# A change to a kernel

A Trainium2 kernel in raw Bass. Each change is traced through the code before it is run; then its result is given, and at the end why.

## The inputs

From the reference program:

~~~python
D_MODEL = 1024
BATCH = 1
SEQ = 256
DEPTH = 1
CTX_LEN = 256
GRID_W = 64
D_RNN = 1024
RNN_HEADS = 4
RNN_HEAD_DIM = D_RNN // RNN_HEADS
CONV_W = 4
LRU_C = 8.0
D_POOL = 1024
POOL_WINDOWS = (2, 4, 8, 16)
POOL_GROUP = D_POOL // len(POOL_WINDOWS)
IN_COLS = 2 * D_RNN + D_POOL + 2 * D_MODEL
N_EXPERTS = 32
TOP_K = 4
D_FF = 1024
SWIGLU_LIMIT = 7.0
SWIGLU_ALPHA = 1.702
EPS = 1e-6
kernel_name = 'hybrid_rglru_pool_moe_block'
_drawn_inputs = setup_inputs
def setup_inputs(seed: int = 0) -> dict:
    key = jax.random.key(seed)
    ks = iter(jax.random.split(key, 40))
    f32 = jnp.float32
    L = DEPTH
    def nrm(shape, scale):
        return jax.random.normal(next(ks), shape, f32) * scale
    def gain(shape):
        return 1.0 + 0.05 * jax.random.normal(next(ks), shape, f32)
    u = jax.random.uniform(next(ks), (L, 2, D_RNN), f32, minval=0.9, maxval=0.999)
    a0 = u ** (1.0 / LRU_C)
    lam = jnp.log(a0) - jnp.log1p(-a0)
    return {
        'x': nrm((BATCH, SEQ, D_MODEL), 1.0),
        'c': nrm((BATCH, D_MODEL), 1.0),
        'ctx': nrm((BATCH, CTX_LEN, D_MODEL), 1.0),
        'c_ctx': nrm((D_MODEL,), 1.0),
        'w_mod': nrm((L, D_MODEL, 6 * D_MODEL), 0.5 * D_MODEL ** -0.5),
        'b_mod': nrm((L, 6 * D_MODEL), 0.02),
        'norm_pre_mix': gain((L, D_MODEL)),
        'norm_post_mix': gain((L, D_MODEL)),
        'norm_pre_ffn': gain((L, D_MODEL)),
        'norm_post_ffn': gain((L, D_MODEL)),
        'w_in': nrm((L, D_MODEL, IN_COLS), D_MODEL ** -0.5),
        'conv_w': nrm((L, CONV_W, D_RNN), CONV_W ** -0.5),
        'conv_b': nrm((L, D_RNN), 0.02),
        'lru_wa': nrm((L, 2, RNN_HEADS, RNN_HEAD_DIM, RNN_HEAD_DIM), RNN_HEAD_DIM ** -0.5),
        'lru_ba': nrm((L, 2, D_RNN), 0.02),
        'lru_wx': nrm((L, 2, RNN_HEADS, RNN_HEAD_DIM, RNN_HEAD_DIM), RNN_HEAD_DIM ** -0.5),
        'lru_bx': nrm((L, 2, D_RNN), 0.02),
        'lru_lambda': lam,
        'pool_w': nrm((L, len(POOL_WINDOWS), POOL_GROUP, POOL_GROUP), POOL_GROUP ** -0.5),
        'pool_scale': 1.0 + 0.1 * jax.random.normal(next(ks), (L, D_POOL), f32),
        'w_rnn_proj': nrm((L, D_RNN, D_MODEL), D_RNN ** -0.5),
        'w_pool_proj': nrm((L, D_POOL, D_MODEL), D_POOL ** -0.5),
        'w_out': nrm((L, D_MODEL, D_MODEL), D_MODEL ** -0.5),
        'router_w': nrm((L, D_MODEL, N_EXPERTS), D_MODEL ** -0.5),
        'router_b': nrm((L, N_EXPERTS), 0.01),
        'exp_w1': nrm((L, N_EXPERTS, D_MODEL, 2 * D_FF), D_MODEL ** -0.5),
        'exp_b1': nrm((L, N_EXPERTS, 2 * D_FF), 0.02),
        'exp_w2': nrm((L, N_EXPERTS, D_FF, D_MODEL), D_FF ** -0.5),
        'exp_b2': nrm((L, N_EXPERTS, D_MODEL), 0.02),
    }
def setup_inputs(seed=0):
    import zlib
    import numpy as np
    out = dict(_drawn_inputs(seed))
    spreads = {}
    factors = {'norm_post_ffn': 4.13, 'lru_ba': 8.0, 'lru_bx': 8.0, 'exp_b1': 8.0, 'exp_b2': 8.0}
    for name, (base, spread) in spreads.items():
        noise = np.random.default_rng([zlib.crc32(name.encode()), seed]).standard_normal(out[name].shape)
        drawn = base * np.exp(spread * noise) if base else spread * noise
        out[name] = __import__('jax').numpy.asarray(drawn.astype(out[name].dtype))
    for name, factor in factors.items():
        out[name] = (out[name] * factor).astype(out[name].dtype)
    return out
~~~

## The kernel

This version passes the check below. Parts that the changes do not touch are left out, as marked.

~~~python
from contextlib import ExitStack
import numpy as np
# ... lines 3 to 8 stand in the diff
ACT = mybir.ActivationFunctionType
AX = mybir.AxisListType
ds = bass.ds
P = 128
D = 1024
KT = D // P
SEQ = 256
CTX = 256
TOK = CTX + SEQ
TT = SEQ // P
HEADS = 4
ROW = 64
ROWS = SEQ // ROW
PAD = 8
PROW = ROW + 2 * PAD
CONV = 4
E = 32
TOPK = 4
SLOTS = 64
MORE = 16
FILL = (3, 1, 2)
# ... lines 30 to 43 left out
HALF = 512
# ... lines 45 to 68 left out
    plan += [("xr", j, "A") for j in range(4)]
    for s in range(2 * HEADS):
        plan += [("lru", s, None), ("xr", s + 4, "A") if s < 4 else ("xp", s - 4, "A")]
    for kind in ("gg", "mr", "mp"):
        plan += [(kind, c, "A") for c in range(4)]
    plan += [("pw", g, "A") for g in range(4)]
    plan += [("rs", n, "A") for n in range(6)]
    plan += [("pp", c, "V") for c in range(4)]
    plan += [("rp", c, "V") for c in range(4)]
    for t in range(TT):
        plan += [("vt", 2 * t, "A"), ("vt", 2 * t + 1, "A"), ("lg", t, "V"), ("rk", t, "V")]
    return plan
def build(nc, I, out):
    ctx = ExitStack()
    with ctx:
        def sb(name, shape, dt=F32):
            return ctx.enter_context(nc.sbuf_tensor(name, shape, dt))
        def sem(name):
            return ctx.enter_context(nc.semaphore(name))
        arena = sb("arena", [P, NSLOT * CW])
        def slot(n, w=CW):
# ... lines 90 to 95 stand in the diff
        hot = sb("hot", [P, 640])
        b2buf = sb("b2buf", [P, D])
        g2row = sb("g2row", [P, D])
        psum = [ctx.enter_context(nc.psum_tensor(f"bank{b}", [P, BANK], F32)) for b in range(8)]
        ident = sb("ident", [P, P])
        ones = sb("ones", [P, P])
        upper = sb("upper", [P, P])
        slotno = sb("slotno", [P, 512])
        ecol = sb("ecol", [P, 96])
        rcol = sb("rcol", [P, 96])
        jcol = sb("jcol", [P, 1])
        icnt = sb("icnt", [P, 4 * ROW])
        vstage = sb("vstage", [P, 2 * P])
        vecT = sb("vecT", [P, NVEC])
        modT = sb("modT", [P, 32])
        sT = sb("sT", [P, 32 * KT])
        small = sb("small", [P, 160])
# ... lines 113 to 120 stand in the diff
        tabE = sb("tabE", [1, ITEMS], I32)
        tabR = sb("tabR", [1, ITEMS], I32)
        more = sb("more", [1, 1], I32)
        rank = sb("rank", [P, TT * E])
        comb = sb("comb", [P, TT * E])
        xin = arena[:, XC * CW:(XC + 2) * CW].rearrange("p (t d) -> p t d", t=4)
        xc = arena[:, XC * CW:(XC + 2) * CW].rearrange("p (j t) -> p j t", j=KT)
        uT = arena[:, UT * CW:(UT + 2) * CW].rearrange("p (j t) -> p j t", j=KT)
        m1 = temps[:, 0:2048]
        m2 = slot(M2)
        ypT = temps[:, 2048:4096].rearrange("p (j t) -> p j t", j=KT)
        mgT = m1.rearrange("p (j t) -> p j t", j=KT)
        hT = vtokb[:, :].rearrange("p (j t) -> p j t", j=KT)
        gT = x1b[:, :].rearrange("p (j t) -> p j t", j=KT)
        x1 = x1b[:, :].rearrange("p (t d) -> p t d", t=TT)
        vtok = vtokb[:, :].rearrange("p (t d) -> p t d", t=TT)
        mG = temps[:, 2048:4096].rearrange("p (t d) -> p t d", t=TT)
        vT = temps[:, 0:2048].rearrange("p (j t) -> p j t", j=KT)
        scratch = slot(M2, D)
        modrow = [temps[:, g * 256:(g + 1) * 256] for g in range(2)]
        modw = [slot(n).rearrange("p (k n) -> p k n", k=4) for n in MOD_SLOTS]
        iotaI = nc.alloc_sbuf_tensor_at("iotaI", [P, 512], I32, offset=RB_at)
        acc = [slot(ACC), slot(ACC + 1)]
        row = {"g1": slot(ROWS_AT, D), "sc2": arena[:, ROWS_AT * CW + D:(ROWS_AT + 1) * CW], "sh2": b2buf[:, :], "g2": g2row[:, :]}
# ... lines 145 to 157 left out
        brow = {g: arena[:, TMP * CW + n * D:TMP * CW + (n + 1) * D] for n, g in enumerate(("g1", "sh2", "sc2", "g2"))}
        nrow = {g: arena[:, TMP * CW + (n + 4) * D:TMP * CW + (n + 5) * D] for n, g in enumerate(("g1", "sc2", "g2"))}
# ... lines 160 to 174 left out
        inc = RB[0:MORE, 864:896]
        combT = RB[0:E, 896:1152]
        posr = RB[0:MORE, 1152:1248].rearrange("p (r e) -> p r e", r=3)
        exc = RB[0:MORE, 1248:1280]
        look = RB[0:MORE, 192:384].rearrange("p (q n) -> p q n", q=2)
        tabf = RB[0:MORE, 384:386]
        turn = RB[0:MORE, 448:480]
        place = RB[0:MORE, 480:512]
        same = RB[0:MORE, 544:576]
        pick, away, back = (RB[0:MORE, 512 + n:513 + n] for n in range(3))
        ixu = sb("ixu", [P, 16], U32)
        b2s = b2buf[0:E, :]
        rank_v = rank[:, :].rearrange("p (t e) -> p t e", t=TT)
        comb_v = comb[:, :].rearrange("p (t e) -> p t e", t=TT)
        sel = hot[:, 0:128].rearrange("p (t c) -> p t c", t=TT)
        selw = hot[:, 128:384].rearrange("p (t c) -> p t c", t=TT)
        gt = hot[:, 384:640]
        xg = temps[:, 0:512].rearrange("p (h j c) -> p h j c", h=2, j=4)
        xgt = temps[:, 512:1024]
        actT = temps[:, 1024:1536].rearrange("p (h j c) -> p h j c", h=2, j=4)
        yS = temps[:, 1536:2048]
# ... lines 196 to 202 stand in the diff
        tokens_landed = [sem(f"tokens_landed{t}") for t in range(4)]
        xres_landed, b2_landed = sem("xres_landed"), sem("b2_landed")
        w_used = sem("w_used")
        mod_landed = [sem(f"mod_landed{n}") for n in range(8)]
        gm_landed = [sem(f"gm_landed{q}") for q in range(4)]
        mod_used, mod_turned, gm_done, uT_act, uT_dve = (
            sem(n) for n in ("mod_used", "mod_turned", "gm_done", "uT_act", "uT_dve"))
        modrow_ready, coef_read, wo_landed, wo_done = (
            sem(n) for n in ("modrow_ready", "coef_read", "wo_landed", "wo_done"))
        mout_ready = sem("mout_ready")
        cnt_done, cnt_read = sem("cnt_done"), sem("cnt_read")
        ct_done, ct_read = sem("ct_done"), sem("ct_read")
        brow_landed, rows_ready = sem("brow_landed"), sem("rows_ready")
        half_used, half_landed = sem("half_used"), sem("half_landed")
        tail_half = {c: sem(f"tail_half{c}") for c in (3, 5)}
# ... lines 218 to 223 stand in the diff
        consts_ready, pads_ready = sem("consts_ready"), sem("pads_ready")
        job_done = sem("job_done")
        read_act, read_dve = sem("read_act"), sem("read_dve")
        ssq_ready, rstd_var, rstd_root, tok_scaled = sem("ssq_ready"), sem("rstd_var"), sem("rstd_root"), sem("tok_scaled")
        silu_th, silu_ready = sem("silu_th"), sem("silu_ready")
        lam_abs, lam_exp, lru_consts = sem("lam_abs"), sem("lam_exp"), sem("lru_consts")
        mod_ready, rows_used = sem("mod_ready"), sem("rows_used")
        conv_done = sem("conv_done")
        gates_done, gates_read, coef_ready, lru_done = sem("gates_done"), sem("gates_read"), sem("coef_ready"), sem("lru_done")
        gelu_ready, yrnn_ready, pool_ready = sem("gelu_ready"), sem("yrnn_ready"), sem("pool_ready")
        merged_ready = sem("merged_ready")
        ssq2_ready, var2, root2, x1_ready, v_ready, ssq3_ready, var3, root3 = (
            sem(n) for n in ("ssq2_ready", "var2", "root2", "x1_ready", "v_ready", "ssq3_ready", "var3", "root3"))
        neg_max, exps_ready, mask_ready, comb_ready = (
            sem(n) for n in ("neg_max", "exps_ready", "mask_ready", "comb_ready"))
        table_ready, table_done, items_ready = sem("table_ready"), sem("table_done"), sem("items_ready")
        sel_ready, selw_ready, gather_done = sem("sel_ready"), sem("selw_ready"), sem("gather_done")
        glu_ready, sig_ready, act_ready = sem("glu_ready"), sem("sig_ready"), sem("act_ready")
        spread_done, gt_ready, y_ready, scatter_done = (
            sem(n) for n in ("spread_done", "gt_ready", "y_ready", "scatter_done"))
        ssq4_ready, var4, root4, out_ready = sem("ssq4_ready"), sem("var4"), sem("root4"), sem("out_ready")
        act_warm = sem("act_warm")
        act_chain, dve_chain, pool_chain, tail_chain = sem("act_chain"), sem("dve_chain"), sem("pool_chain"), sem("tail_chain")
# ... lines 247 to 265 left out
        w_in, w_mod = I["w_in"][0], I["w_mod"][0]
        chunks, chunk_no = [], {}
        for kind, n, _ in plan:
            c = None
            if kind == "xr" and n < 2:
                c = [(w_in[n * HALF:(n + 1) * HALF, 0:HALF].rearrange("(k p) n -> p k n", p=P), 0)]
            elif kind == "xr" and n >= 4 and n % 2 == 0:
                c = [(cols(w_in, n // 2), 0)]
            elif kind == "lru":
                h, d = n // 2, n % 2
                c = [(I[w][0, d, h].rearrange("(k p) n -> p k n", p=P), q * 512)
# ... lines 277 to 279 left out
            elif kind == "pw" and n == 0:
                c = [(I["pool_w"][0].rearrange("g (k p) n -> p g k n", p=P), 0)]
            elif kind in ("rp", "pp"):
                c = [(cols(I[{"rp": "w_rnn_proj", "pp": "w_pool_proj"}[kind]][0], n), 0)]
# ... lines 284 to 329 left out
        def four_rows(e, c):
            return I["exp_w1"][0, ds(e, 1), c // 2 * 512:(c // 2 + 1) * 512, :].rearrange("a (p r) n -> p (a r) n", r=4)
        def expert_src(e, c):
            if c < 4:
                return I["exp_w1"][0, ds(e, 1), c * 256:(c + 1) * 256, :].rearrange("a (p r) n -> p (a r) n", r=2)
            return I["exp_w2"][0, ds(e, 1), (c - 4) * 512:(c - 3) * 512, :].rearrange("a (p r) n -> p (a r) n", r=4)
        def load_vectors(eng, names):
            for name, n in names:
                src = I[name]
# ... lines 339 to 344 left out
        def xrows(src):
            return src.broadcast_to([P, src.shape[-1]])
        block = ctx.enter_context(nc.Block())
        @block.sync
        def _(sp):
# ... lines 350 to 376 left out
            def load_mod(g):
                for n in range(4):
                    r = slice(n * 256, (n + 1) * 256)
                    for w in range(2):
                        o = w * D + g * HALF
                        sp.dma_start(modw[2 * (2 * g + n // 2) + w][:, n % 2 * 2:n % 2 * 2 + 2, :],
                                     w_mod[r, o:o + HALF].rearrange("(k p) n -> p k n", p=P)).then_inc(mod_landed[4 * g + n], 16)
            for t in range(4):
                src = I["ctx" if t < 2 else "x"][0, t % 2 * P:(t % 2 + 1) * P, :]
                sp.dma_start(xin[:, t, :], src).then_inc(tokens_landed[t], 16)
            load_vectors(sp, (ROWS1 + ROWS2)[1::2])
            for n, parts in enumerate(chunks):
# ... lines 389 to 407 left out
                if n == chunk_no["rp", 0]:
                    sp.wait_ge(job_done, number["rs", 5] + 1)
                    sp.wait_ge(g2_part, 1)
                    for c in range(4):
                        sp.dma_start(wo_w[c], I["w_out"][0, c * 256:(c + 1) * 256, :].rearrange(
# ... lines 413 to 421 left out
            sp.dma_start(x1, I["x"][0].rearrange("(t p) d -> p t d", p=P)).then_inc(xres_landed, 16)
# ... lines 423 to 428 left out
            sp.dma_start(b2s, I["exp_b2"][0]).then_inc(b2_landed, 16)
# ... lines 430 to 447 left out
            with sp.Fori(NP - 1, last_item + 1) as i:
                e = sp.value_load(tabE[0:1, ds(i, 1)], min_val=0, max_val=E - 1)
                for c in range(CPI):
                    sp.wait_ge(w_used, (i - 1) * CPI + (c + 1))
                    load_last(e, c)
            for t in range(TT):
                for half in range(2):
                    r = slice(half * HALF, (half + 1) * HALF)
                    sp.wait_ge(out_ready, 2 * t + half + 1)
                    sp.dma_start(out[0, t * P:(t + 1) * P, r], x1[:, t, r]).then_inc(out_written, 16)
            sp.wait_ge(out_written, 16 * 2 * TT)
        @block.gpsimd
        def _(pool):
            g = nc.gpsimd
            chain = [0]
            def link(ins):
                chain[0] += 1
                ins.then_inc(pool_chain, 1)
                pool.wait_ge(pool_chain, chain[0])
            g.memset(ident[:, :], 0.0)
            g.memset(upper[:, :], 1.0)
            g.memset(sT[:, :], 0.0)
            link(g.memset(ones[:, :], 1.0))
            g.affine_select(out=ident[:, :], in_=ident[:, :], compare_op=ALU.not_equal, fill=1.0, base=0,
# ... lines 472 to 477 stand in the diff
            link(g.tensor_copy(ecol[:, :], iotaI[:, 0:96]))
            link(g.iota(iotaI[:, 0:96], pattern=[[1, 3], [0, 32]], base=1, channel_multiplier=0))
            link(g.tensor_copy(rcol[:, :], iotaI[:, 0:96]))
            link(g.iota(iotaI[:, 0:1], pattern=[[0, 1]], base=1, channel_multiplier=1))
            link(g.tensor_copy(jcol[:, :], iotaI[:, 0:1]))
            g.memset(xrp[:, :, :, 0:2], 0.0)
            g.memset(xrp[:, :, :, CP - 1:CP], 0.0).then_inc(consts_ready, 1)
# ... lines 485 to 494 stand in the diff
                if q in GM_AT[:n]:
                    pool.wait_ge(gm_done, max(m for m in range(n) if GM_AT[m] == q) + 1)
                pool.dma_start(slot(GM_SLOTS[q]), w_mod[k * P:(k + 1) * P, (h + 1) * CW:(h + 2) * CW]).then_inc(gm_landed[q], 16)
            for g_row, c in (("g1", 2), ("sh2", 3), ("sc2", 4), ("g2", 5)):
# ... lines 499 to 508 stand in the diff
                if i + 1 < FETCHED:
                    bias_rows_of(i + 1)
                else:
                    if i + 1 == FETCHED:
                        pool.wait_ge(items_ready, 1)
                    bias_rows_of(pool.value_load(tabE[0:1, i + 1:i + 2], min_val=0, max_val=E - 1))
            last_item = pool.value_load(more[0:1, 0:1], min_val=0, max_val=MORE - 1) + (NP - 1)
            with pool.Fori(FIXED, last_item) as i:
                pool.wait_ge(w_used, i * CPI + 1)
                bias_rows_of(pool.value_load(tabE[0:1, ds(i + 1, 1)], min_val=0, max_val=E - 1))
        @block.tensor
        def _(pe):
            mm = nc.tensor.matmul
            job = [0]
            def start_job(kind, n):
                m = job[0]
                if (kind, n) in TAIL_BANK:
                    if (kind, n) in BANK_AFTER:
                        pe.wait_ge(*read_of(*BANK_AFTER[kind, n]))
                    else:
                        pe.wait_ge(v_ready, 1)
                    return bank_of(kind, n)
                if m >= 4:
                    reader, count = read_at[m - 4]
                    pe.wait_ge(read_act if reader == "A" else read_dve, count)
                return psum[4 + m % 4]
            def end_job(ins):
                job[0] += 1
                ins.then_inc(job_done, 1)
            def arrive(kind, n):
                c = chunk_no[kind, n]
                pe.wait_ge(ring_landed[c % RING], landed[c])
                return chunk_of(kind, n)
            def wo(t, h, k0=0, k1=KT):
                for k in range(k0, k1):
                    last = mm(psum[2 * t + h][:, :], mgT[:, k, t * P:(t + 1) * P],
                              wo_w[k // 2][:, k % 2, h * HALF:(h + 1) * HALF], start=(k == 0), stop=(k == KT - 1))
                if k1 == KT:
                    last.then_inc(wo_done, 1)
            def fill(b, n, w=BANK):
# ... lines 549 to 555 stand in the diff
                bias_products()
# ... lines 557 to 564 stand in the diff
                for k in range(KT):
                    n = 2 * g + k // 4
                    if g == 0 and k == 6:
                        pe.wait_ge(consts_ready, 2)
                        fill(psum[3], 1, 256)
                    pe.wait_ge(mod_landed[4 * g + k // 2], 32)
                    for q in range(2):
                        for w in range(2):
                            c = 32 * (2 * q + w)
                            cols_q = modw[2 * n + w][:, k % 4, :].rearrange("p (j q n) -> p q j n", j=2, q=2)[:, q]
                            last = mm(psum[2 * g][c:c + 32, 0:256], sT[:, 32 * k:32 * k + 32], cols_q,
                                      start=(k == 0), stop=(k == KT - 1))
                    last.then_inc(mod_used, 1)
            def turn_mod(g):
                pe.wait_ge(modrow_ready, g + 1)
                for j in range(2):
                    last = nc.tensor.transpose(psum[2 * g + 1][:, j * P:(j + 1) * P], modrow[g][:, j * P:(j + 1) * P], ident[:, :])
                last.then_inc(mod_turned, 1)
            def xr_rows(j, k):
                pe.wait_ge(uT_act if k % 2 else uT_dve, k // 2 + 1)
                w = chunk_of("xr", k // 4).rearrange("p (k n) -> p k n", k=4)
                return mm(bank_of("xr", j)[:, :], w[:, k % 4, j * P:(j + 1) * P], uT[:, k, :], start=(k == 0), stop=(k == KT - 1))
            pe.wait_ge(consts_ready, 1)
            for kind, n, _ in plan:
                if kind == "lru":
# ... lines 590 to 597 left out
                    for q in range(2):
                        for j in range(2):
                            for k in range(2):
                                last = mm(psum[2 * q + j][:, :], w[:, q, k, j * P:(j + 1) * P],
# ... lines 602 to 635 left out
                if kind == "vec":
                    pe.wait_ge(vecs_landed, 16 * 13)
                    nc.tensor.transpose(b[:, 0:P], vstage[:, 0:P], ident[:, :])
                    end_job(nc.tensor.transpose(b[:, P:P + 64], vstage[0:64, P:2 * P], ident[0:64, 0:64]))
                elif kind == "xt":
                    t, q = n // 2, n % 2
                    for j in range(4):
                        k = 4 * q + j
                        last = nc.tensor.transpose(b[:, j * P:(j + 1) * P], xin[:, t, k * P:(k + 1) * P], ident[:, :])
                    end_job(last)
                elif kind == "xr":
                    w = arrive("xr", n - n % 2).rearrange("p (k n) -> p k n", k=KT)
                    j = n % 2
                    for k in range(KT):
                        last = mm(b[:, :], w[:, k, j * P:(j + 1) * P], uT[:, k, :], start=(k == 0), stop=(k == KT - 1))
                    end_job(last)
                elif kind in ("xp", "gg", "mr", "mp", "rp", "pp"):
                    if kind == "rp" and n == 0:
                        pe.wait_ge(yrnn_ready, 1)
                    if kind == "rp" and n == 3:
                        pe.wait_ge(gates_read, 2 * HEADS)
                        pe.wait_ge(sh2_ready, 1)
                        mm(psum[3][:, 0:E], ones[:, :], sh2sum, start=True, stop=True).then_inc(rb_summed, 1)
# ... lines 659 to 662 left out
                    for j in range(2):
                        for k in range(KT):
                            last = mm(b[:, j * SEQ:(j + 1) * SEQ], w[:, k, j * P:(j + 1) * P], src[:, k, :],
                                      start=(k == 0), stop=(k == KT - 1))
                    end_job(last)
                elif kind == "pw":
# ... lines 669 to 672 left out
                    for j in range(2):
                        for k in range(2):
                            last = mm(b[:, j * SEQ:(j + 1) * SEQ], w[:, n, k, j * P:(j + 1) * P],
                                      xpp[:, n, k * ROWS:(k + 1) * ROWS, PAD:PAD + ROW], start=(k == 0), stop=(k == 1))
                    end_job(last)
                elif kind == "rs":
                    pe.wait_ge(gm_done, 16)
                    end_job(mm(b[:, :], ones[:, :], acc[n // 4][:, n % 4 * HALF:(n % 4 + 1) * HALF], start=True, stop=True))
                elif kind == "vt":
# ... lines 682 to 699 left out
                    for j in range(4):
                        k = 4 * q + j
                        last = nc.tensor.transpose(b[:, j * P:(j + 1) * P], mG[:, t, k * P:(k + 1) * P], ident[:, :])
                    end_job(last)
                elif kind == "lg":
                    if n == 0:
                        wo(1, 1, 2, 6)
                        pe.wait_ge(late_landed, 16 * 6)
                    for k in range(KT):
                        if k % 4 == 0:
                            pe.wait_ge(*read_of("vt", 2 * n + k // 4))
                        last = mm(b[:, 0:E], vT[:, k, n * P:(n + 1) * P], rw[:, k * E:(k + 1) * E],
                                  start=(k == 0), stop=(k == KT - 1))
                    end_job(last)
                elif kind == "rk" and n == 0:
                    wo(1, 1, 6, KT)
                    pe.wait_ge(mask_ready, 1)
                    end_job(mm(b[:, 0:E], upper[:, :], mask[:, 0, :], start=True, stop=True))
                elif kind == "rk":
                    fill(b, FILL[2])
                    mm(b[:, 0:E], ones[:, :], mask[:, 0, :], start=True, stop=False)
                    pe.wait_ge(mask_ready, 2)
                    end_job(mm(b[:, 0:E], upper[:, :], mask[:, 1, :], start=False, stop=True))
                    mm(psum[2][:, 0:E], ones[:, :], mask[:, 0, :], start=True, stop=False)
                    mm(psum[2][:, 0:E], ones[:, :], mask[:, 1, :], start=False, stop=True).then_inc(cnt_done, 1)
            def turn_weights():
                pe.wait_ge(comb_ready, 1)
                pe.wait_ge(*read_of("vt", 2))
                for t in range(TT):
                    last = nc.tensor.transpose(psum[0][0:E, t * P:(t + 1) * P], comb_v[:, t, :], ident[:, :])
                last.then_inc(ct_done, 1)
            def first_gather():
                pe.wait_ge(v_ready, TT)
                pe.wait_ge(sel_ready, 1)
                for q in range(2):
                    r = slice(q * 256, (q + 1) * 256)
                    if q:
                        pe.wait_ge(cnt_read, 1)
                    for t in range(TT):
                        for h in range(2):
                            last = mm(psum[3 - q][h * SLOTS:(h + 1) * SLOTS, r], sel[:, t, :],
                                      vtok[:, t, h * HALF + q * 256:h * HALF + (q + 1) * 256], start=(t == 0), stop=(t == TT - 1))
                    last.then_inc(gather_half, 1)
            def first_turn(q):
# ... lines 744 to 746 left out
                for j in range(2 * q, 2 * q + 2):
                    last = nc.tensor.transpose(psum[1 + 6 * q][:, j * P:(j + 1) * P], xgt[:, q * 256 + j % 2:q * 256 + 256:2], ident[:, :])
                last.then_inc(xT_done, 1)
            def gather(n):
                pe.wait_ge(sel_ready, n + 1)
                b = psum[6]
                for t in range(TT):
                    for h in range(2):
                        last = mm(b[h * SLOTS:(h + 1) * SLOTS, :], sel[:, t, :], vtok[:, t, h * HALF:(h + 1) * HALF],
                                  start=(t == 0), stop=(t == TT - 1))
                last.then_inc(gather_done, 1)
            def turn_tokens(n):
                pe.wait_ge(xgt_ready, n + 2)
                b = psum[4]
                for j in range(4):
                    src = xgt[:, j:HALF:4] if by_four(n) else xgt[:, j // 2 * 256 + j % 2:j // 2 * 256 + 256:2]
                    last = nc.tensor.transpose(b[:, j * P:(j + 1) * P], src, ident[:, :])
# ... lines 764 to 774 left out
            def first_map(i, first=False):
                for c in range(4):
# ... lines 777 to 781 left out
                    for r in range(2):
# ... lines 783 to 786 left out
                        for q in range(2):
                            for h in range(2):
                                o = q * D + h * HALF
                                last = mm(psum[4 + q][h * SLOTS:(h + 1) * SLOTS, :], xg[:, kx // 4, kx % 4, :],
                                          w1_at[s][:, r, o:o + HALF], start=False, stop=(k == KT - 1))
# ... lines 792 to 794 left out
            def second_map(i):
                for c in range(2):
                    s = slot_of(i, 4 + c)
                    arrive_half(i, 4 + c)
                    for r in range(4):
                        if r == 2:
                            arrive_rest(i, 4 + c)
                        for h in range(2):
                            last = mm(psum[6][h * SLOTS:(h + 1) * SLOTS, :], actT[:, c, r, :],
                                      w2_at[s][:, r, h * HALF:(h + 1) * HALF], start=(c == 0 and r == 0), stop=(c == 1 and r == 3))
                    last.then_inc(w_used, 1)
            def second_map_halves(i):
                for q in range(2):
                    for c in range(2):
# ... lines 809 to 811 left out
                        for r in range(4):
                            if q == 0 and r == 2:
                                arrive_rest(i, 4 + c)
                            for h in range(2):
                                o = h * HALF + q * 256
                                last = mm(psum[6 + q][h * SLOTS:(h + 1) * SLOTS, 0:256], actT[:, c, r, :], w2_at[s][:, r, o:o + 256],
                                          start=(c == 0 and r == 0), stop=(c == 1 and r == 3))
                    last.then_inc(y_half, 1)
            def scatter_halves(n):
                pe.wait_ge(gt_ready, n + 1)
                for t in range(TT):
                    for q in range(2):
                        pe.wait_ge(y_ready, n + (1 + q))
                        for h in range(2):
                            r = slice(h * SLOTS, (h + 1) * SLOTS)
                            last = mm(psum[2 * t + h][:, q * 256:(q + 1) * 256], gt[r, t * P:(t + 1) * P], yS[r, q * 256:(q + 1) * 256],
                                      start=False, stop=False, skip_group_check=True)
                    last.then_inc(scatter_done, 1)
            def scatter(n):
                pe.wait_ge(gt_ready, n + 1)
                pe.wait_ge(y_ready, n + 1)
                for t in range(TT):
                    for h in range(2):
                        r = slice(h * SLOTS, (h + 1) * SLOTS)
                        last = mm(psum[2 * t + h][:, :], gt[r, t * P:(t + 1) * P], yS[r, :],
                                  start=False, stop=False, skip_group_check=True)
                    last.then_inc(scatter_done, 1)
            def turn_table():
                pe.wait_ge(table_ready, 1)
                bank_read(7)
                for q in range(2):
                    last = mm(psum[7][0:1, q * MORE:(q + 1) * MORE], tabf[:, q:q + 1], ident[0:MORE, 0:MORE],
                              start=True, stop=True)
                last.then_inc(table_done, 1)
            def sum_g2():
                pe.wait_ge(g2_part, 1)
                for h in range(2):
                    mm(psum[2 + h][:, :], ones[:, :], g2row[:, h * HALF:(h + 1) * HALF], start=True, stop=True).then_inc(g2_summed, 1)
            def bias_rows():
# ... lines 851 to 854 left out
                for t in range(TT):
                    for half in range(2):
                        mm(psum[2 * t + half][:, :], combT[:, t * P:(t + 1) * P], b2s[:, half * 512:(half + 1) * 512],
                           start=True, stop=False, skip_group_check=True)
            def item(i, first=False, last=False):
                pe.wait_ge(bsel_ready, i + 1)
# ... lines 861 to 880 left out
                for j in range(4):
                    turned = nc.tensor.transpose(psum[7][:, j * P:(j + 1) * P], actf[:, j:HALF:4], ident[:, :])
# ... lines 883 to 886 left out
                for t in range(TT):
                    turned = nc.tensor.transpose(psum[5][:, t * P:(t + 1) * P], selw[:, t, :], ident[:, :])
# ... lines 889 to 909 left out
        def _(act):
# ... lines 911 to 913 left out
            def link(ins):
                chain[0] += 1
                ins.then_inc(act_chain, 1)
                act.wait_ge(act_chain, chain[0])
# ... lines 918 to 920 left out
            act.wait_ge(consts_ready, 1)
            a.activation(small[:, 100:102], ones[:, 0:2], ACT.Sqrt)
            for t in range(4):
                act.wait_ge(tokens_landed[t], 16)
                a.activation(temps[:, 2048:3072], xin[:, t, :], ACT.Square, accum_out=stat[:, t:t + 1]).then_inc(ssq_ready, 1)
                act.wait_ge(ssq_ready, t + 1)
                if t % 2:
                    act.wait_ge(rstd_var, t // 2 + 1)
                    a.activation(stat[:, 7 + t:9 + t], stat[:, 3 + t:5 + t], ACT.Sqrt).then_inc(rstd_root, 1)
            a.activation(small[:, 102:104], ones[:, 0:2], ACT.Tanh)
            act.wait_ge(*read_of("vec", 0))
            a.activation(small[:, 0:16], vecT[:, 0:16], ACT.Tanh, scale=0.5).then_inc(silu_th, 1)
            for n in range(4, 8):
                b = job_of("xt", n)
                t, q = n // 2, n % 2
                a.activation(uT[:, 4 * q:4 * q + 4, t * P:(t + 1) * P], b[:, :].rearrange("p (j t) -> p j t", j=4),
                             ACT.Copy).then_inc(read_act, 1)
            act.wait_ge(lam_abs, 1)
            a.activation(lamw[:, 16:32], lamw[:, 0:16], ACT.Exp, scale=-1.0).then_inc(lam_exp, 1)
            for g in range(2):
                act.wait_ge(mod_ready, g + 1)
                act.wait_ge(read_act, read_at[number["xt", 7]][1])
                act.wait_ge(read_dve, read_at[number["xt", 3]][1])
                for k in range(4 * g + 1, 4 * g + 4, 2):
                    for s in range(2):
                        m = 1 - s
                        u = uT[:, k, s * CTX:(s + 1) * CTX]
                        c = 8 * g + 2 * k + m
# ... lines 949 to 955 stand in the diff
            act.wait_ge(consts_ready, 2)
            def take_xr(j):
                b = job_of("xr", j)
                if j >= 2:
                    act.wait_ge(conv_done, j - 1)
                a.activation(xrp[:, j % 2, :, 2:2 + CTX], b[:, :].rearrange("p (s t) -> p s t", s=2),
                             ACT.Copy).then_inc(read_act, 1)
            for j in range(4):
                take_xr(j)
            act.wait_ge(lru_consts, 1)
            for s in range(2 * HEADS):
                h, d = s // 2, s % 2
                act.wait_ge(gates_done, s + 1)
                if s:
                    act.wait_ge(coef_read, s)
                for j in range(2):
                    c = d * KT + 2 * h + j
                    a.activation(thr[:, j, :], psum[j][:, :], ACT.Tanh, bias=lamw[:, 64 + c:65 + c], scale=0.5)
                    ins = a.activation(thi[:, j, :], psum[2 + j][:, :], ACT.Tanh, bias=lamw[:, 80 + c:81 + c], scale=0.5)
                ins.then_inc(gates_read, 1)
                act.wait_ge(gates_read, s + 1)
# ... lines 977 to 981 left out
                                       scale=lamw[:, 112 + c:113 + c])
                link(ins)
                a.activation(rt, tnh, ACT.Sqrt).then_inc(coef_ready, 1)
                if s < 4:
                    take_xr(s + 4)
                else:
                    gi = s - 4
                    b = job_of("xp", gi)
                    if gi == 0:
                        act.wait_ge(pads_ready, 1)
                    ins = a.activation(xpp[:, gi, :, PAD:PAD + ROW], b[:, :].rearrange("p (r q) -> p r q", q=ROW), ACT.Copy)
                    ins.then_inc(read_act, 1)
            for c in range(4):
                b = job_of("gg", c)
                a.activation(x1b[:, c * 512:(c + 1) * 512], b[:, :], ACT.Copy).then_inc(read_act, 1)
            act.wait_ge(read_act, read_at[number["gg", 3]][1])
            a.activation(x1b[:, :], x1b[:, :], ACT.Gelu_apprx_tanh).then_inc(gelu_ready, 1)
            for kind, dst in (("mr", m1), ("mp", m2)):
                if kind == "mp":
                    act.wait_ge(gm_done, GM_EARLY)
# ... lines 1002 to 1007 stand in the diff
                    c = COL["pool_scale"] + 2 * gi + j
                    ins = a.activation(ypT[:, 2 * gi + j, :], b[:, j * SEQ:(j + 1) * SEQ], ACT.Copy,
                                       scale=vecT[:, c:c + 1])
                ins.then_inc(read_act, 1)
            for n in range(6):
                b = job_of("rs", n)
                r = row[ACC_ROWS[n // 4][n % 4 // 2]]
                a.activation(r[:, n % 2 * HALF:(n % 2 + 1) * HALF], b[:, :], ACT.Copy).then_inc(read_act, 1)
            a.activation(stat[:, 16:18], ones[:, 0:2], ACT.Sqrt).then_inc(act_warm, 1)
            act.wait_ge(act_warm, 1)
            act.wait_ge(rows_ready, 1)
            for kk in range(KT):
                act.dma_start(sh2T[:, kk:kk + 1], row["sh2"][0:1, kk * P:(kk + 1) * P]).then_inc(sh2_turned, 16)
            act.wait_ge(merged_ready, 4)
            def square_mix(t, h):
                act.wait_ge(wo_done, 2 * t + h + 1)
                a.activation(scratch[:, h * HALF:(h + 1) * HALF], psum[2 * t + h][:, :], ACT.Square, scale=0.5,
                             accum_out=small[:, 64 + 2 * t + h:65 + 2 * t + h]).then_inc(ssq2_ready, 1)
                act.wait_ge(ssq2_ready, 2 * t + h + 1)
            def roots(t):
                act.wait_ge(var2, t + 1)
                a.activation(stat[:, 16 + t:17 + t], stat[:, 14 + t:15 + t], ACT.Sqrt).then_inc(root2, 1)
                for h in range(2):
                    n = 2 * t + h
                    act.wait_ge(x1_ready, n + 1)
                    a.activation(scratch[:, h * HALF:(h + 1) * HALF], x1[:, t, h * HALF:(h + 1) * HALF], ACT.Square,
# ... lines 1034 to 1054 left out
            def take_first():
                for q in range(2):
                    r = slice(q * 256, (q + 1) * 256)
# ... lines 1058 to 1070 left out
            def item(i, last=False):
                act.wait_ge(glu_ready, i + 1)
                a.activation(sg, glu, ACT.Sigmoid, scale=ALPHA).then_inc(sig_ready, 1)
                if isinstance(i, int) and i == 0:
                    for h in range(2):
                        act.wait_ge(g2_summed, h + 1)
                        a.activation(g2row[:, h * HALF:(h + 1) * HALF], psum[2 + h][:, :], ACT.Copy).then_inc(g2_ready, 1)
# ... lines 1078 to 1116 left out
        def _(dve):
            v = nc.vector
            chain = [0]
            def link(ins):
                chain[0] += 1
                ins.then_inc(dve_chain, 1)
                dve.wait_ge(dve_chain, chain[0])
# ... lines 1124 to 1132 left out
            for h in range(2):
                dve.wait_ge(ssq_ready, 2 * h + 2)
                v.tensor_scalar(stat[:, 4 + 2 * h:6 + 2 * h], stat[:, 2 * h:2 * h + 2], 1.0 / D, EPS, ALU.mult, ALU.add).then_inc(rstd_var, 1)
# ... lines 1136 to 1152 left out
            dve.wait_ge(consts_ready, 1)
# ... lines 1154 to 1157 left out
            def take_mod(g):
# ... lines 1159 to 1162 left out
                bm = col("b_mod", 0, 16).rearrange("p (w k s) -> p w k s", w=2, s=1)[:, :, 4 * g:4 * g + 4, :].broadcast_to(
# ... lines 1164 to 1167 left out
                gb = col("norm_pre_mix", 4 * g, 4).rearrange("p (k s) -> p k s", s=1).broadcast_to([P, 4, 2])
# ... lines 1169 to 1263 left out
            for gi in range(4):
# ... lines 1265 to 1277 left out
                inv = icnt[:, gi * ROW:(gi + 1) * ROW].rearrange("p (a q) -> p a q", a=1).broadcast_to(
# ... lines 1279 to 1281 left out
                v.tensor_tensor(xs, p[:, :, 8:72], xs, ALU.subtract).then_inc(pool_ready, 1)
# ... lines 1283 to 1289 left out
            v.tensor_tensor(g2row[:, :], acc[1][:, D:2 * D], nrow["g2"], ALU.mult)
# ... lines 1291 to 1299 left out
            for c in range(4):
                r = slice(c * 512, (c + 1) * 512)
# ... lines 1302 to 1306 left out
            dve.wait_ge(late_landed, 16 * 6)
            sh = sh2T[:, :].rearrange("p (k e) -> p k e", e=1).broadcast_to([P, KT, E])
            link(v.tensor_tensor(sh2rw, rw[:, :].rearrange("p (k e) -> p k e", k=KT), sh, ALU.mult))
            v.tensor_reduce(sh2sum, sh2rw.rearrange("p k e -> p e k"), AX.X, ALU.add).then_inc(sh2_ready, 1)
            for c in range(4):
                r = slice(c * 512, (c + 1) * 512)
# ... lines 1313 to 1318 left out
            def one_hot(e, r):
                for t in range(TT):
                    ins = v.tensor_scalar(sel[:, t, :], slotno[:, ds(r * 128, SLOTS)], rank[:, ds(e + t * E, 1)], None,
                                          ALU.is_equal)
                ins.then_inc(sel_ready, 1)
            def weighted(e, r):
                for t in range(TT):
                    ins = v.tensor_scalar(selw[:, t, :], slotno[:, ds(r * 128, 128)], rank[:, ds(e + t * E, 1)],
                                          comb[:, ds(e + t * E, 1)], ALU.is_equal, ALU.mult)
                ins.then_inc(selw_ready, 1)
            ib = ecol[:, 0:E].rearrange("p (k e) -> p k e", k=1).broadcast_to([P, TOPK, E])
            def mix_half(t, h):
                dve.wait_ge(ssq2_ready, 2 * t + h + 1)
                r = slice(h * HALF, (h + 1) * HALF)
                return v.tensor_tensor(mG[:, t, r], psum[2 * t + h][:, :], row["g1"][:, r], ALU.mult)
            def tokens_of(t):
                dve.wait_ge(ssq2_ready, 2 * t + 2)
                link(v.tensor_tensor(stat[:, 12 + t:13 + t], small[:, 64 + 2 * t:65 + 2 * t], small[:, 65 + 2 * t:66 + 2 * t], ALU.add))
                v.tensor_scalar(stat[:, 14 + t:15 + t], stat[:, 12 + t:13 + t], 1.0 / D, EPS, ALU.mult, ALU.add).then_inc(var2, 1)
# ... lines 1338 to 1341 left out
                for h in range(2):
                    r = slice(h * HALF, (h + 1) * HALF)
                    v.scalar_tensor_tensor(x1[:, t, r], mG[:, t, r], stat[:, 18 + t:19 + t], x1[:, t, r],
                                           ALU.mult, ALU.add).then_inc(x1_ready, 1)
                for h in range(2):
                    r = slice(h * HALF, (h + 1) * HALF)
                    dve.wait_ge(x1_ready, 2 * t + h + 1)
                    if h:
# ... lines 1350 to 1352 left out
                        v.tensor_scalar(stat[:, 22 + t:23 + t], stat[:, 20 + t:21 + t], 1.0 / D, EPS, ALU.mult, ALU.add).then_inc(var3, 1)
# ... lines 1354 to 1359 left out
            def route(t):
# ... lines 1361 to 1368 left out
                xb = ixf[:, t, 0:TOPK].rearrange("p (k e) -> p k e", e=1).broadcast_to([P, TOPK, E])
# ... lines 1370 to 1394 left out
            for t in range(TT):
                wb = ew[:, t, :].rearrange("p (k e) -> p k e", e=1).broadcast_to([P, TOPK, E])
# ... lines 1397 to 1402 left out
            for r in range(3):
                ins = v.tensor_scalar(ovr[:, r, :], cnt, float(SLOTS * (r + 1)), None, ALU.is_gt)
# ... lines 1405 to 1420 left out
            link(v.tensor_tensor(exc, inc, ovs, ALU.subtract))
            link(v.tensor_tensor(exc, exc, same, ALU.subtract))
# ... lines 1423 to 1441 left out
            def item(i, last=False):
# ... lines 1443 to 1445 left out
                if not last:
# ... lines 1447 to 1450 left out
                    else:
                        e1 = dve.value_load(tabE[0:1, ds(i + 1, 1)], min_val=0, max_val=E - 1)
                        r1 = dve.value_load(tabR[0:1, ds(i + 1, 1)], min_val=0, max_val=3)
# ... lines 1454 to 1482 left out
            def mout_half(t, half):
# ... lines 1484 to 1487 left out
                r = slice(half * HALF, (half + 1) * HALF)
                return v.tensor_tensor(mout[:, t, r], psum[2 * t + half][:, :], row["g2"][:, r], ALU.mult)
            def variance(t):
                dve.wait_ge(ssq4_ready, 2 * t + 2)
                then(v.tensor_tensor(small[:, 36 + t:37 + t], small[:, 32 + t:33 + t], small[:, 34 + t:35 + t], ALU.add))
                v.tensor_scalar(small[:, 38 + t:39 + t], small[:, 36 + t:37 + t], 1.0 / D, EPS, ALU.mult, ALU.add).then_inc(var4, 1)
            def output(t):
                dve.wait_ge(root4, t + 1)
                then(v.reciprocal(small[:, 42 + t:43 + t], small[:, 40 + t:41 + t]))
                for half in range(2):
                    r = slice(half * HALF, (half + 1) * HALF)
# ... lines 1499 to 1510 left out
_INS = ["x", "c", "ctx", "c_ctx", "w_mod", "b_mod", "norm_pre_mix", "norm_post_mix", "norm_pre_ffn",
        "norm_post_ffn", "w_in", "conv_w", "conv_b", "lru_wa", "lru_ba", "lru_wx", "lru_bx", "lru_lambda",
        "pool_w", "pool_scale", "w_rnn_proj", "w_pool_proj", "w_out", "router_w", "router_b",
        "exp_w1", "exp_b1", "exp_w2", "exp_b2"]
def kernel(**inputs):
# ... lines 1516 to 1523 left out
    out = nc.dram_tensor("out", (1, SEQ, D), F32, kind="ExternalOutput").ap()
# ... lines 1525 to 1527 left out
~~~

## The check

Each version is built for the chip and then run in the instruction-level simulator with its race detector on. The run must end, and the outputs must be finite and agree with the reference within bounds. A version can fail by a data race, a semaphore race, a deadlock, NaN or inf, wrong values, a read of memory that it has not written, or a refusal by the build. The simulator fills memory that was never written with NaN and refuses most reads of bytes that still belong to an earlier tile. The race detector takes semaphore waits and drains, with what follows from them, as order. Queue order serves between TensorE's matmuls and transposes, except in the row-tile case below; on another engine it does not order a compute instruction's write after an earlier compute instruction's read, whatever the distance. It also counts as data races, when nothing orders them, two engines on one PSUM bank and 32-partition quadrant, reads included; two matmuls from different row tiles of one tiling mode into one bank and quadrant; and two Pool instructions in which different Q7 cores both read or both write the same 16 partitions, the cores being counted from each operand's start partition. A wait on an engine's compute instruction covers its earlier compute instructions. Most reads of SBUF or PSUM bytes last written under another tensor's name are refused, padding included.

## Change 1, to the kernel above

~~~diff
--- before.py
+++ after.py
@@ -3,6 +3,7 @@
 import concourse.bass as bass
 from concourse import mybir
 F32 = mybir.dt.float32
+BF16 = mybir.dt.bfloat16
 I32 = mybir.dt.int32
 U32 = mybir.dt.uint32
 ALU = mybir.AluOpType
@@ -90,6 +91,7 @@
             return arena[:, n * CW:n * CW + w]
         vtokb = sb("vtokb", [P, 2048])
         x1b = sb("x1b", [P, 2048])
+        temps_at = -(-nc.sbuf_base // 32) * 32
         temps = sb("temps", [P, 4096])
         RB_at = -(-nc.sbuf_base // 32) * 32
         RB = sb("RB", [P, 1408])
@@ -113,8 +115,9 @@
         lamw = sb("lamw", [P, 8 * 16])
         amod = sb("amod", [P, 2 * KT])
         stat = sb("stat", [P, 32])
-        b1r = sb("b1r", [P, HALF])
-        bsel = sb("bsel", [P, 4 * SLOTS])
+        b1p = sb("b1p", [P, 2 * D], BF16)
+        bsel = sb("bsel", [P, SLOTS], BF16)
+        unit = sb("unit", [P, E], BF16)
         rw = sb("rw", [P, KT * E])
         rb = sb("rb", [P, E])
         sh2T = sb("sh2T", [P, KT])
@@ -196,7 +199,7 @@
         glu, sg, lin, actf = (temps[:, 2048 + q * HALF:2560 + q * HALF] for q in range(4))
         mout = temps[:, 0:2048].rearrange("p (t d) -> p t d", t=TT)
         wo_w = [slot(n).rearrange("p (k n) -> p k n", k=2) for n in OUT_SLOTS]
-        bselq = bsel[:, :].rearrange("p (q c) -> p q c", q=4)
+        b1f = temps[:, 2048:4096]
         ring_landed = [sem(f"ring_landed{r}") for r in range(RING)]
         expert_landed = [sem(f"expert_landed{n}") for n in range(WSLOTS)]
         vecs_landed, late_landed = sem("vecs_landed"), sem("late_landed")
@@ -218,6 +221,7 @@
         g2_part, g2_summed, g2_ready, y_half = (sem(n) for n in ("g2_part", "g2_summed", "g2_ready", "y_half"))
         sh2_turned, sh2_ready, rb_summed, w_ready, gather_half = (
             sem(n) for n in ("sh2_turned", "sh2_ready", "rb_summed", "w_ready", "gather_half"))
+        unit_ready, b1_ready = sem("unit_ready"), sem("b1_ready")
         bsel_ready, xgt_ready, xT_done, xg_ready = sem("bsel_ready"), sem("xgt_ready"), sem("xT_done"), sem("xg_ready")
         actT_done, actT_ready = sem("actT_done"), sem("actT_ready")
         out_written = sem("out_written")
@@ -472,6 +476,9 @@
                             pattern=[[-1, P]], channel_multiplier=1)
             g.affine_select(out=upper[:, :], in_=upper[:, :], compare_op=ALU.is_gt, fill=0.0, base=0,
                             pattern=[[1, P]], channel_multiplier=-1).then_inc(consts_ready, 1)
+            pool.wait_ge(consts_ready, 1)
+            link(g.tensor_tensor(unit[:, :], ident[:, 0:E], ident[:, 2 * E:3 * E], ALU.add))
+            g.tensor_tensor(unit[:, :], unit[:, :], ident[:, 3 * E:4 * E], ALU.add).then_inc(unit_ready, 1)
             link(g.iota(iotaI[:, :], pattern=[[64, 4], [0, 2], [1, 64]], base=1, channel_multiplier=0))
             link(g.tensor_copy(slotno[:, :], iotaI[:, :]))
             link(g.iota(iotaI[:, 0:96], pattern=[[0, 3], [1, 32]], base=0, channel_multiplier=0))
@@ -485,10 +492,17 @@
             xz = xpp[:, :, :, :].rearrange("p g r q -> p (g r) q")
             g.memset(xz[:, :, 0:PAD], 0.0)
             g.memset(xz[:, :, PAD + ROW:PROW], 0.0).then_inc(pads_ready, 1)
+            def split_bias():
+                pool.wait_ge(late_landed, 16 * 6)
+                link(g.tensor_copy(b1p[:, :], b1f))
+                link(g.tensor_tensor(b1f[64:P, :], b1f[64:P, :], b1p[64:P, :], ALU.subtract))
+                link(g.tensor_copy(b1p[64:P, :], b1f[64:P, :]))
+                g.tensor_tensor(b1p[96:P, :], b1f[96:P, :], b1p[96:P, :], ALU.subtract).then_inc(b1_ready, 1)
             pool.wait_ge(mod_used, 2 * KT)
             for n in range(16):
                 k, h, q = n // 2, n % 2, GM_AT[n]
                 if n == GM_EARLY:
+                    split_bias()
                     pool.wait_ge(lru_done, 2 * HEADS)
                 if n >= GM_EARLY:
                     pool.wait_ge(job_done, number["gg", 0] + 1 + (n - GM_EARLY))
@@ -499,10 +513,10 @@
                 pool.dma_start(brow[g_row], xrows(I["b_mod"][0:1, c * D:(c + 1) * D])).then_inc(brow_landed, 16)
             for g_row, name in (("g1", "norm_post_mix"), ("sc2", "norm_pre_ffn"), ("g2", "norm_post_ffn")):
                 pool.dma_start(nrow[g_row], xrows(I[name])).then_inc(brow_landed, 16)
-            unit = ident[:, :].rearrange("p (q e) -> p e q", q=4)
             def bias_rows_of(e):
-                one = unit[:, ds(e, 1), :].rearrange("p a q -> p q a").broadcast_to([P, 4, SLOTS])
-                g.tensor_copy(bselq, one).then_inc(bsel_ready, 1)
+                g.tensor_copy(bsel[:, :], unit[:, ds(e, 1)].broadcast_to([P, SLOTS])).then_inc(bsel_ready, 1)
+            pool.wait_ge(unit_ready, 1)
+            pool.wait_ge(b1_ready, 1)
             bias_rows_of(0)
             for i in range(FIXED):
                 pool.wait_ge(w_used, i * CPI + 1)
@@ -549,7 +563,7 @@
                 for _ in range(n):
                     mm(b[:, 0:w], ones[:, :], slotno[:, 0:w], start=True, stop=True)
             def first_bias():
-                pe.wait_ge(late_landed, 16 * 6)
+                pe.wait_ge(b1_ready, 1)
                 pe.wait_ge(bsel_ready, 1)
                 pe.wait_ge(*read_of("vt", 0))
                 bank_read(4)
@@ -557,8 +571,8 @@
             def bias_products():
                 for q in range(4):
                     h = q % 2
-                    r = slice(q * E, (q + 1) * E)
-                    mm(psum[4 + q // 2][h * SLOTS:(h + 1) * SLOTS, :], bselq[r, q, :], b1r[r, :], start=True, stop=False)
+                    mm(psum[4 + q // 2][h * SLOTS:(h + 1) * SLOTS, :], bsel[:, :], b1p[:, q * HALF:(q + 1) * HALF],
+                       start=True, stop=False)
             def bank_read(b):
                 pe.wait_ge(*read_of(*max((key for key in number if bank_of(*key) is psum[b]), key=lambda key: number[key])))
             def mod_columns(g):
@@ -949,7 +963,7 @@
                         ins = a.activation(u, u, ACT.Identity, bias=modT[:, c:c + 1], scale=amod[:, 2 * k + m:2 * k + m + 1])
                     ins.then_inc(uT_act, 1)
             for q in range(4):
-                act.dma_start(b1r[q * E:(q + 1) * E, :], I["exp_b1"][0][:, q * HALF:(q + 1) * HALF]).then_inc(late_landed, 16)
+                act.dma_start(b1f[q * E:(q + 1) * E, :], I["exp_b1"][0]).then_inc(late_landed, 16)
             act.dma_start(rw[:, :].rearrange("p (k e) -> p k e", k=KT),
                           I["router_w"][0].rearrange("(k p) e -> p k e", p=P)).then_inc(late_landed, 16)
             act.dma_start(rb[:, :], I["router_b"].broadcast_to([P, E])).then_inc(late_landed, 16)
@@ -1002,6 +1016,7 @@
                 for c in range(4):
                     b = job_of(kind, c)
                     a.activation(dst[:, c * 512:(c + 1) * 512], b[:, :], ACT.Tanh, scale=0.5).then_inc(read_act, 1)
+            act.wait_ge(b1_ready, 1)
             for gi in range(4):
                 b = job_of("pw", gi)
                 for j in range(2):
~~~

### Trace

1. Hunks in order.
- `BF16` is added.
- `temps_at` is recorded before `temps`; no printed line uses it.
- `b1r` [128,512] F32 and `bsel` [128,256] F32 become `b1p` [128,2048] BF16, `bsel` [128,64] BF16 and `unit` [128,32] BF16.
- `bselq` goes and `b1f = temps[:, 2048:4096]` comes.
- Semaphores `unit_ready` and `b1_ready` are added.
- Pool builds `unit` from three column blocks of `ident`.
- Pool gets `split_bias()`, called at `n == GM_EARLY`.
- `bias_rows_of` copies one column of `unit`, after two new waits.
- `first_bias` waits on `b1_ready` instead of `late_landed`.
- `bias_products` uses all 128 partitions of `bsel` and `b1p`, into banks 4 and 5.
- ACT loads `exp_b1` four times into `b1f`.
- ACT waits on `b1_ready` before the `pw` loop.

2. Space and names. Per partition the change removes 2048 + 1024 = 3072 B and adds 4096 + 128 + 64 = 4288 B, a growth of 1216 B. The total cannot be formed, since `CW` and `NSLOT` are not printed. `iotaI` still sits at `RB_at`, computed just before `RB`. The old local `unit` in the Pool function is removed, so the name there reaches the new buffer, and `b1f` is a slice of `temps` itself, so no second tensor name covers those bytes.

3. Building `unit`. Are the inputs finished? `upper`'s `affine_select` carries `consts_ready`, and `pool.wait_ge(consts_ready, 1)` covers it and the earlier `ident` select. The first add is linked, so the second, in place over `unit`, reads finished bytes. All operands start at partition 0, so each Q7 core keeps its own partitions.

4. Is a block of `ident` missing? `unit` sums columns 0:32, 64:96 and 96:128. For expert e, ones stand in partitions e, 64+e and 96+e; partition 32+e holds 0. Columns 32:64 are skipped. Whether that is a fault depends on what `b1p` holds in rows 32 to 63, taken in step 6.

5. Loading `b1f`. Each DMA moves `I["exp_b1"][0]`, [32,2048], to rows 32q to 32q+31, so all 128 rows hold the bias of expert p mod 32. The increments are 4 for these, 1 for `rw` and 1 for `rb`: 6×16 = 96, matching `pool.wait_ge(late_landed, 16 * 6)`. Only the full count is used, as the Trainium skill's DMA page requires. Earlier ACT squares write `temps[:, 2048:3072]`; ACT waits `ssq_ready` up to 4 before issuing these DMAs, so the old writes are done.

6. `split_bias` by value. The first copy gives every row hi = bf16(b). The subtraction on rows 64:128 leaves b − hi in `b1f`. The copy makes `b1p` rows 64:128 the bf16 of that, mid. The last line writes rows 96:128 with bf16(b − hi − mid), lo. Rows 0:32 are hi, 32:64 a second hi, 64:96 mid, 96:128 lo. The selector must skip the second hi, and step 4's zero block does exactly that. Rows 32:64 are still finite because the q=1 DMA wrote them, so 0 times them is 0. Three bf16 terms carry about 24 bits, so the bias keeps essentially fp32 value.

7. `split_bias` and the Q7 cores. Operands starting at 64 or 96 put core 0 on partitions that core 4 or 6 served before. Is any pair unordered? The first three instructions are each linked and waited on, which also covers the earlier `xz` memsets. The last has no link. After it Pool performs waits and `dma_start`s; the next printed compute is `bias_rows_of(0)`, behind `pool.wait_ge(b1_ready, 1)`. Every change of core mapping thus has a completion wait, the fix the skill's GPSIMD page names for work of different cores.

8. Legality of the Pool operands. The starts 64 and 96 are quadrant boundaries, all memory is SBUF, and output and inputs cover equal shapes. An fp32 input, a bf16 input and a bf16 output are mixed in one elementwise subtract; the Trainium skill does not say that Pool demands one dtype there, and only a 32-bit integer exact add is given as a special case. The in-place outputs coincide exactly with an input. This leaves a small build risk, not a found fault.

9. Other uses of `temps[:, 2048:4096]` while `b1f` lives. `ypT` is written by ACT in the `pw` loop, now after `act.wait_ge(b1_ready, 1)`; that increment is on Pool's last instruction, covering all its reads and writes. `mG`, `glu`, `sg`, `lin` and `actf` come after the merge, which consumes `ypT`. `m1` and `modrow` stay within columns 0:2048. `thr`, `thi`, `tnh`, `rt` and the DVE pooling scratch are defined in lines left out; the printed `brow` and `nrow` use an arena region `TMP`, but where the LRU scratch lies cannot be read. No printed line overlaps the live interval.

10. Can the new waits form a cycle? ACT's DMAs wait for the mod and `uT` work. Pool at `n = GM_EARLY` waits for those DMAs before `lru_done`. ACT's new wait stands after its `mp` block, which already requires `gm_done` at `GM_EARLY`, hence Pool's earlier loads. What Pool needs from ACT before signalling `b1_ready` stands ahead of ACT's new wait. `pads_ready` is signalled before `split_bias`. No cycle appears.

11. `bias_rows_of`. `unit[:, ds(e, 1)]` is [128,1] and is broadcast to [128,64], the shape of `bsel`; e runs 0 to 31 and the start is a multiple of 2 bytes. For item 0, `bsel_ready` becomes 1. At i = 0 Pool waits `w_used` 1, after PE's first chunk of item 0 and so after that item's bias products, then writes `bsel` and raises `bsel_ready` to 2. A middle trip i waits i·`CPI`+1 and raises it to i+2; the last `Fori` trip keeps the same form. The overwrite always follows PE's read.

12. `bias_products`. For q = 0..3 the outputs are bank 4 rows 0:64, bank 4 rows 64:128, bank 5 rows 0:64 and bank 5 rows 64:128. Columns q·512 match the old `b1r` mapping. K is 128, M is 64, N is 512, and both operands are bf16. Do the two `start=True` in one bank clear each other? They write disjoint quadrants, and the PSUM page places the cleared region at bank × written quadrants. Output stays fp32, and `first_map` adds with `start=False`. With full K there are no different row tiles left among these four.

13. The removed `late_landed` wait in `first_bias`. `b1_ready` follows Pool's own wait of 96, so nothing is lost; `lg` still waits 96 before `rw`, and the DVE `sh2rw` line does too. Later items read only `b1p`, unchanged after `b1_ready`.

14. Weighing. The zero block of `unit` fits the split, the core remapping is fenced by links and `b1_ready`, and the waits have no cycle. The riskiest new access is Pool's use of `b1f` inside `temps`, closed toward `ypT` by `act.wait_ge(b1_ready, 1)`. What remains is unprinted scratch placement and a builder objection to the mixed bf16 work. The forecast is a pass.

Verdict before the run: it passes the check (chance of passing: 76 in 100).

### Result

The version passed the check. It also gave the right result on a Trainium2 chip.

## Why change 1 passed

A near version failed with a data race:

~~~text
RaceCondition: Single-core race (core 0)
WRITE(temps) without proper synchronization with prior op READ(temps) which is Pool instruction #36, but this WRITE is only synchronized with Pool instructions through #25.
Prior Instruction I-1448 :  PL TensorTensor wait:S[pool_chain]>=13 out=[dt.bfloat16@b1p_set+196608:[[2048, 32], [1, 2048]]] in=[dt.float32@temps_set+395264:[[4096, 32], [1, 2048]], dt.bfloat16@b1p_set+196608:[[2048, 32], [1, 2048]]] op=AluOpType.subtract  update:S[b1_ready]++1
[cut]
~~~

From that version to this one:

~~~diff
--- before.py
+++ after.py
@@ -1017,4 +1017,5 @@
                     b = job_of(kind, c)
                     a.activation(dst[:, c * 512:(c + 1) * 512], b[:, :], ACT.Tanh, scale=0.5).then_inc(read_act, 1)
+            act.wait_ge(b1_ready, 1)
             for gi in range(4):
                 b = job_of("pw", gi)
~~~

`b1f = temps[:, 2048:4096]` shares its bytes with `ypT`. Pool's `split_bias()` reads and rewrites `b1f`, while ACT fills `ypT` in the `pw` loop. ACT's earlier `act.wait_ge(gm_done, GM_EARLY)` does not order the two: the products it counts use loads issued before `n == GM_EARLY`, where `split_bias()` begins. The line that does is `act.wait_ge(b1_ready, 1)` before the `pw` loop. `b1_ready` sits on the last subtract of `split_bias()`, and by the check's rule a wait on an engine's compute instruction covers its earlier compute instructions.

The near version lacks only that wait. Its message names the prior READ as the TensorTensor that carries `update:S[b1_ready]++1`, I-1448. The offsets agree: 196608 = 96·2048 is row 96 of `b1p`, and 395264 = 96·4096 + 2048 is row 96, column 2048 of `temps`, so it is `b1p[96:P, :]` from `b1f[96:P, :]`. The WRITE was ordered only through Pool instruction #25, while the read is #36. The message does not name the writer; ACT's first `ypT` activation is the likely one, being the write the added wait guards. The deciding rule comes from the check and the message.

In the kernel before the change Pool did not use this half of `temps` for the bias. The simulator pass and the separate chip run both gave the right result.

The trace in hindsight. The forecast was right. Step 9 decided it: it set `ypT` against `b1f` and named `act.wait_ge(b1_ready, 1)`, the line whose absence failed the near version. The recounts agree: 4288 − 3072 = 1216 B, and 6·16 = 96.



Step 8's doubt about the mixed-dtype subtract and step 9's about unprinted scratch in `temps` are settled for this check by the pass, which includes the build. Step 9's claim that `mG` and `glu` come after a merge that consumes `ypT`, and step 11's that `w_used` 1 follows the bias products, rest partly on lines left out.

To carry over. When a change stages data in a slice of a scratch buffer that another engine later fills under a different view, find that engine's first write and the wait that puts it after the last staging read. A wait on work issued before the staging began does not serve.
